# A change to a kernel

A Trainium2 kernel in Tile. Each change is traced through the code before it is run; then its result is given, and at the end why.

## The reference

~~~python
import jax, jax.numpy as jnp
from jax import lax
import numpy as np
D_MODEL = 1024
BATCH = 1
SEQ = 4096
DEPTH = 1
DEC_BATCH = 1
DEC_SEQ = 64
PAST_LEN = 1024
CHUNK = 64
SUB = 16
N_SUB = CHUNK // SUB
GLA_HEADS = 4
GLA_V = D_MODEL // 2
GLA_K = GLA_V // 2
GLA_DK = GLA_K // GLA_HEADS
GLA_DV = GLA_V // GLA_HEADS
GATE_RANK = 16
GATE_TAU = 16.0
HGRN_HEADS = 4
HGRN_W = D_MODEL - GLA_V
HGRN_D = HGRN_W // HGRN_HEADS
D_MIX = GLA_V + HGRN_W
IN_SPLITS = (GLA_K, GLA_K, GLA_V, GLA_V, GATE_RANK, HGRN_W, HGRN_W, HGRN_W, HGRN_W)
IN_COLS = sum(IN_SPLITS)
EPS = 1e-6
kernel_name = 'hymba_gla_hgrn2_stream_step'
def rms_norm(x, g):
    xf = x.astype(jnp.float32)
    y = xf * lax.rsqrt(jnp.mean(xf * xf, axis=-1, keepdims=True) + EPS)
    return (y * g.astype(jnp.float32)).astype(x.dtype)
def chunked_gla(q, k, v, g, s0):
    B, T, H, K = q.shape
    V = v.shape[-1]
    out_dtype = v.dtype
    pad = (-T) % CHUNK
    n = (T + pad) // CHUNK
    def to_chunks(a):
        a = jnp.pad(a.astype(jnp.float32), ((0, 0), (0, pad), (0, 0), (0, 0)))
        return a.reshape(B, n, CHUNK, H, a.shape[-1]).transpose(1, 0, 3, 2, 4)
    pos = jnp.arange(CHUNK)
    off_mask = pos[None, None, :] < (jnp.arange(N_SUB) * SUB)[:, None, None]
    diag_mask = jnp.tril(jnp.ones((SUB, SUB), dtype=bool))[:, :, None]
    def step(S, inp):
        qc, kc, vc, gc = inp
        b = jnp.cumsum(gc, axis=2)
        o_inter = jnp.einsum('bhck,bhkv->bhcv', qc * jnp.exp(b), S)
        qs = qc.reshape(B, H, N_SUB, SUB, K)
        ks = kc.reshape(B, H, N_SUB, SUB, K)
        vs = vc.reshape(B, H, N_SUB, SUB, V)
        bs = b.reshape(B, H, N_SUB, SUB, K)
        r = bs[:, :, :, 0] - gc.reshape(B, H, N_SUB, SUB, K)[:, :, :, 0]
        q_off = qs * jnp.exp(bs - r[:, :, :, None])
        k_off = kc[:, :, None] * jnp.exp(jnp.minimum(r[:, :, :, None] - b[:, :, None], 0.0))
        a_off = jnp.where(off_mask, jnp.einsum('bhnlk,bhnsk->bhnls', q_off, k_off), 0.0)
        diff = bs[:, :, :, :, None] - bs[:, :, :, None]
        decay = jnp.exp(jnp.where(diag_mask, diff, -jnp.inf))
        a_diag = jnp.einsum('bhntsk,bhnsk->bhnts', qs[:, :, :, :, None] * decay, ks)
        o_intra = (jnp.einsum('bhnls,bhsv->bhnlv', a_off, vc)
                   + jnp.einsum('bhnts,bhnsv->bhntv', a_diag, vs))
        b_last = b[:, :, -1]
        S_new = (S * jnp.exp(b_last)[..., None]
                 + jnp.einsum('bhck,bhcv->bhkv', kc * jnp.exp(b_last[:, :, None] - b), vc))
        return S_new, o_inter + o_intra.reshape(B, H, CHUNK, V)
    S, o = lax.scan(step, s0.astype(jnp.float32),
                    (to_chunks(q), to_chunks(k), to_chunks(v), to_chunks(g)))
    o = o.transpose(1, 0, 3, 2, 4).reshape(B, n * CHUNK, H, V)[:, :T]
    return o.astype(out_dtype), S
def mixer_layer(x, c, s_gla, s_hgrn, w_ada, b_ada, g_pre, w_in, w_alpha, b_alpha,
                g_on_gla, lb, g_on_hgrn, w_out, g_post):
    B, T, _ = x.shape
    mod = jnp.einsum('bd,de->be', c, w_ada) + b_ada
    shift, scale, gate = jnp.split(mod, 3, axis=-1)
    h = rms_norm(x, g_pre) * (1 + scale[:, None]) + shift[:, None]
    p = jnp.einsum('btd,de->bte', h, w_in)
    q_a, k_a, v_a, z_a, a_lr, q_h, f_h, i_h, z_h = jnp.split(
        p, np.cumsum(IN_SPLITS)[:-1].tolist(), axis=-1)
    log_alpha = jax.nn.log_sigmoid(
        (jnp.einsum('btr,rk->btk', a_lr, w_alpha) + b_alpha).astype(jnp.float32)) / GATE_TAU
    o_a, s_a = chunked_gla(
        q_a.reshape(B, T, GLA_HEADS, GLA_DK) * GLA_DK ** -0.5,
        k_a.reshape(B, T, GLA_HEADS, GLA_DK),
        v_a.reshape(B, T, GLA_HEADS, GLA_DV),
        log_alpha.reshape(B, T, GLA_HEADS, GLA_DK), s_gla)
    f = lb + (1.0 - lb) * jax.nn.sigmoid(f_h.astype(jnp.float32))
    o_h, s_h = chunked_gla(
        jax.nn.silu(q_h).reshape(B, T, HGRN_HEADS, HGRN_D),
        (1.0 - f).reshape(B, T, HGRN_HEADS, HGRN_D),
        i_h.reshape(B, T, HGRN_HEADS, HGRN_D),
        jnp.log(f).reshape(B, T, HGRN_HEADS, HGRN_D), s_hgrn)
    o_a = rms_norm(o_a, g_on_gla).reshape(B, T, GLA_V) * jax.nn.silu(z_a)
    o_h = rms_norm(o_h, g_on_hgrn).reshape(B, T, HGRN_W) * jax.nn.silu(z_h)
    o = jnp.einsum('bte,ed->btd', jnp.concatenate([o_a, o_h], axis=-1), w_out)
    y = x + gate[:, None] * rms_norm(o, g_post)
    return y, s_a, s_h
def setup_inputs(seed: int = 0) -> dict:
    key = jax.random.key(seed)
    ks = jax.random.split(key, 20)
    nrm = jax.random.normal
    f32 = jnp.float32
    return {
        'x_prompt': nrm(ks[0], (BATCH, SEQ, D_MODEL), f32),
        'x_sample': nrm(ks[1], (DEC_BATCH, DEC_SEQ, D_MODEL), f32),
        'c_prompt': nrm(ks[2], (BATCH, D_MODEL), f32),
        'c_sample': nrm(ks[3], (DEC_BATCH, D_MODEL), f32),
        'state_gla': 0.3 * nrm(ks[4], (DEPTH, DEC_BATCH, GLA_HEADS, GLA_DK, GLA_DV), f32),
        'state_hgrn': 0.3 * nrm(ks[5], (DEPTH, DEC_BATCH, HGRN_HEADS, HGRN_D, HGRN_D), f32),
        'w_ada': 0.5 * D_MODEL ** -0.5 * nrm(ks[6], (DEPTH, D_MODEL, 3 * D_MODEL), f32),
        'b_ada': 0.02 * nrm(ks[7], (DEPTH, 3 * D_MODEL), f32),
        'g_pre': 1.0 + 0.05 * nrm(ks[8], (DEPTH, D_MODEL), f32),
        'w_in': D_MODEL ** -0.5 * nrm(ks[9], (DEPTH, D_MODEL, IN_COLS), f32),
        'w_alpha': GATE_RANK ** -0.5 * nrm(ks[10], (DEPTH, GATE_RANK, GLA_K), f32),
        'b_alpha': 0.1 * nrm(ks[11], (DEPTH, GLA_K), f32),
        'g_onorm_gla': 1.0 + 0.05 * nrm(ks[12], (DEPTH, GLA_DV), f32),
        'hgrn_lb_logits': 0.3 * nrm(ks[13], (DEPTH + 1, HGRN_W), f32),
        'g_onorm_hgrn': 1.0 + 0.05 * nrm(ks[14], (DEPTH, HGRN_D), f32),
        'w_out': D_MIX ** -0.5 * nrm(ks[15], (DEPTH, D_MIX, D_MODEL), f32),
        'g_post': 1.0 + 0.05 * nrm(ks[16], (DEPTH, D_MODEL), f32),
    }
def reference(x_prompt, x_sample, c_prompt, c_sample, state_gla, state_hgrn, w_ada, b_ada, g_pre,
              w_in, w_alpha, b_alpha, g_onorm_gla, hgrn_lb_logits, g_onorm_hgrn, w_out, g_post):
    lower_bounds = jnp.cumsum(jax.nn.softmax(hgrn_lb_logits.astype(jnp.float32), axis=0), axis=0)
    bp = x_prompt.shape[0]
    zero_gla = jnp.zeros((bp, GLA_HEADS, GLA_DK, GLA_DV), jnp.float32)
    zero_hgrn = jnp.zeros((bp, HGRN_HEADS, HGRN_D, HGRN_D), jnp.float32)
    yp, ys = x_prompt, x_sample
    gla_p, hgrn_p, gla_s, hgrn_s = [], [], [], []
    for l in range(DEPTH):
        wl = (w_ada[l], b_ada[l], g_pre[l], w_in[l], w_alpha[l], b_alpha[l], g_onorm_gla[l],
              lower_bounds[l], g_onorm_hgrn[l], w_out[l], g_post[l])
        yp, sa, sh = mixer_layer(yp, c_prompt, zero_gla, zero_hgrn, *wl)
        gla_p.append(sa)
        hgrn_p.append(sh)
        ys, sa, sh = mixer_layer(ys, c_sample, state_gla[l], state_hgrn[l], *wl)
        gla_s.append(sa)
        hgrn_s.append(sh)
    new_gla_prompt = jnp.stack(gla_p).astype(x_prompt.dtype)
    new_hgrn_prompt = jnp.stack(hgrn_p).astype(x_prompt.dtype)
    new_gla_sample = jnp.stack(gla_s).astype(state_gla.dtype)
    new_hgrn_sample = jnp.stack(hgrn_s).astype(state_hgrn.dtype)
    return (yp, ys, new_gla_prompt, new_hgrn_prompt, new_gla_sample, new_hgrn_sample)
_drawn_inputs = setup_inputs
def setup_inputs(seed=0):
    import zlib
    import numpy as np
    out = dict(_drawn_inputs(seed))
    spreads = {}
    factors = {'state_gla': 2.837, 'state_hgrn': 6.958, 'g_onorm_gla': 3.762, 'g_onorm_hgrn': 3.771}
    for name, (base, spread) in spreads.items():
        noise = np.random.default_rng([zlib.crc32(name.encode()), seed]).standard_normal(out[name].shape)
        drawn = base * np.exp(spread * noise) if base else spread * noise
        out[name] = __import__('jax').numpy.asarray(drawn.astype(out[name].dtype))
    for name, factor in factors.items():
        out[name] = (out[name] * factor).astype(out[name].dtype)
    return out
~~~

## The kernel

This version passes the check below. Parts that the changes do not touch are left out, as marked.

~~~python
from contextlib import ExitStack
import concourse.bass as bass
import concourse.tile as tile
from concourse import mybir
F32 = mybir.dt.float32
F32R = mybir.dt.float32r
I32 = mybir.dt.int32
U8 = mybir.dt.uint8
AF = mybir.ActivationFunctionType
ALU = mybir.AluOpType
PSUM = bass.MemoryType.PSUM
DRAM = bass.MemoryType.DRAM
P = 128
D = 1024
KT = D // P
GROUP = 256
EPS = 1e-6
TAU = 16.0
C_QA, C_VA, C_ZA, C_AL, C_QH, C_FH, C_IH, C_ZH = 0, 512, 1024, 1536, 1552, 2064, 2576, 3088
NLOW = 5
class Kernel:
    def __init__(self, ctx, tc, t):
        self.ctx, self.tc, self.nc, self.t = ctx, tc, tc.nc, t
        self.seq = t["x_prompt"].shape[1]
        self.dec = t["x_sample"].shape[1]
        n = self.seq // GROUP
        self.groups = []
        for g in range(n):
            tl = [("p", g * GROUP + j * P, P, j * P) for j in range(GROUP // P)]
            if g == n - 1:
                tl.append(("s", 0, self.dec, GROUP))
            self.groups.append(tl)
        self.ng = n
    def pool(self, ctx, name, bufs=1, space=None):
        kw = {} if space is None else {"space": space}
        return ctx.enter_context(self.tc.tile_pool(name=name, bufs=bufs, **kw))
    BANKS = {"pj": 3, "tp": 1, "at": 2, "o": 1, "ms": 1}
    def ps(self, tag):
        return self.pp.tile([P, 512], F32, name=f"ps_{tag}", bufs=self.BANKS[tag])
    def tokens(self, g):
        return sum(r for _, _, r, _ in self.groups[g])
    def rstd(self, ms, n):
        nc = self.nc
        r, w = ms.shape[0], ms.shape[1]
        yt = self.small.tile([P, 4], F32, name="nwt_y")
        ut = self.small.tile([P, 4], F32, name="nwt_u")
        y, u = yt[:r, :w], ut[:r, :w]
        yi = yt.bitcast(I32)[:r, :w]
        nc.vector.tensor_scalar(ms, ms, 1.0 / n, EPS, ALU.mult, ALU.add)
        nc.vector.tensor_scalar(yi, ms.bitcast(I32), 1, None, ALU.logical_shift_right)
        nc.vector.tensor_scalar(yi, yi, -1.0, float(0x5F3759DF), ALU.mult, ALU.add)
        for _ in range(3):
            nc.vector.scalar_tensor_tensor(u, y, -0.5, y, ALU.mult, ALU.mult)
            nc.vector.tensor_tensor(u, u, ms, ALU.mult)
            nc.vector.scalar_tensor_tensor(y, u, 1.5, y, ALU.add, ALU.mult)
        return y
    def split(self, hi, lo, src):
        self.nc.scalar.copy(hi, src)
        self.nc.vector.tensor_tensor(lo, src, hi.bitcast(F32), ALU.subtract)
    def load_w(self, kt, pieces, tag="wu", stage=None):
        nc = self.nc
        w = sum(n for _, n in pieces)
        st = stage() if stage else self.wstage.tile([P, 528], F32, name="wst")
        o = 0
        for c, n in pieces:
            nc.sync.dma_start(st[:, o : o + n], self.t["w_in"][0, kt * P : (kt + 1) * P, c : c + n])
            o += n
        u = self.wunit(tag)
        self.split(u[:, :w], u[:, w : 2 * w], st[:, :w])
        return u[:, : 2 * w].rearrange("p (two c) -> p two c", two=2)
    def wunit(self, tag):
        return self.wpool.tile([P, 1056 if tag == "wv" else 1024], F32R, name=tag, bufs=8 if tag == "wv" else 16)
    def setup(self):
        nc, t, ctx = self.nc, self.t, self.ctx
        c = self.pool(ctx, "const")
        self.small = self.pool(ctx, "small", 4)
# ... lines 77 to 84 left out
        for g, tl in enumerate(self.groups):
            self.h_d.append(dram.tile([P, KT, self.tokens(g)], F32, name=f"h_d{g}"))
            self.oa_d.append([dram.tile([r, 512], F32, name=f"oa_d{g}_{j}") for j, (_, _, r, _) in enumerate(tl)])
            self.oh_d.append([dram.tile([r, 512], F32, name=f"oh_d{g}_{j}") for j, (_, _, r, _) in enumerate(tl)])
        self.gate_d = dram.tile([2, D], F32, name="gate_d")
        self.gate_p = dram.tile([8, 512], F32, name="gate_p")
        nc.scalar.preload_act_table_set("natural_log_exp_and_others")
        self.ident = c.tile([P, P], F32, name="ident")
        self.col = col = c.tile([P, 52], F32, name="col")
        self.c4 = c.tile([P, KT, 4], F32R, name="c4")
        self.gs = c.tile([P, KT, 2], F32, name="gs")
        self.sh = c.tile([P, KT, 2], F32, name="sh")
        self.mask = c.tile([P, NLOW, 64], U8, name="mask")
        self.dmask = c.tile([P, 2, 64], F32, name="dmask")
        self.balpha = col[:, 40:42]
        self.lb = c.tile([P, 4], F32, name="lb")
        self.oml = c.tile([P, 4], F32, name="oml")
        self.wal = c.tile([80, 256], F32R, name="wal")
        self.ats = [c.tile([P, 80], F32R, name=f"at{i}") for i in range(3)]
        with ExitStack() as s:
            one = self.pool(s, "setup")
            ap = self.pool(s, "ada", 3)
            rows = one.tile([52, P], F32, name="rows")
            v = lambda a: a.rearrange("(k p) -> k p", p=P)
            nc.sync.dma_start(rows[0:8], v(t["c_prompt"][0]))
            nc.sync.dma_start(rows[8:16], v(t["c_sample"][0]))
            nc.sync.dma_start(self.ident, t["ident"])
            pr = self.ps("tp")
            nc.tensor.transpose(pr[:, :16], rows[:16], self.ident[:16, :16])
            nc.vector.tensor_copy(col[:, :16], pr[:, :16])
            cT = col[:, 0:16].rearrange("p (s k) -> p k s", s=2)
            self.split(self.c4[:, :, 0:2], self.c4[:, :, 2:4], cT)
# ... lines 117 to 126 left out
            make = lambda n: ap.tile([P, D], F32R, name=n, bufs=3)
            for i, e in enumerate((1, 0)):
                pas = self.ada(lambda: ap.tile([P, D], F32, name="ada_st", bufs=4), make, e * D)
                am = ap.tile([4, D], F32, name="am", bufs=1)
# ... lines 131 to 135 left out
                m4 = ap.tile([P, KT, 4], F32, name="m4", bufs=1)
# ... lines 137 to 145 left out
    def setup_late(self):
# ... lines 147 to 153 left out
        nc.scalar.activation(e0, e0, AF.Exp)
        nc.vector.tensor_tensor(mx, e0[:, 0:4], e0[:, 4:8], ALU.add)
        nc.vector.reciprocal(mx, mx)
        nc.vector.tensor_tensor(self.lb, e0[:, 0:4], mx, ALU.mult)
        nc.vector.tensor_scalar(self.oml, self.lb, -1.0, 1.0, ALU.mult, ALU.add)
        war = self.etile()[:80, :256]
        nc.gpsimd.memset(war, 0.0)
        for i in range(3):
            nc.sync.dma_start(war[32 * i : 32 * i + 16], t["w_alpha"][0])
        wa = self.wal
        nc.vector.tensor_copy(wa, war)
        nc.vector.tensor_tensor(wa[32:64], war[32:64], wa[32:64].bitcast(F32), ALU.subtract)
        for a in self.ats:
            nc.gpsimd.memset(a.bitcast(F32), 0.0)
        m32 = self.etile().bitcast(I32)[:, : NLOW * 64].rearrange("p (l j) -> p l j", l=NLOW)
        nc.sync.dma_start(m32, t["mask"])
        nc.gpsimd.tensor_copy(self.mask, m32)
        nc.sync.dma_start(self.dmask, t["dmask"])
    def ada(self, stage, make, c0):
        nc = self.nc
        pas = [self.ps("pj") for _ in range(2)]
        for kt in range(KT):
            st = stage()
            nc.sync.dma_start(st, self.t["w_ada"][0, kt * P : (kt + 1) * P, c0 : c0 + D])
            hi, lo = make("ogh"), make("ogl")
            self.split(hi, lo, st)
            for i, u in enumerate((hi, lo)):
                for n in range(2):
                    nc.tensor.matmul(
                        pas[n][:4], self.c4[:, kt, :], u[:, n * 512 : n * 512 + 512],
                        start=kt == 0 and i == 0, stop=kt == KT - 1 and i == 1,
                    )
        return pas
    def gate_rows(self):
        nc, t = self.nc, self.t
        sts = [self.xp.tile([P, D], F32, name="xt", bufs=2) for _ in range(2)]
        slots = [st[:, i * 512 : i * 512 + 512] for st in sts for i in range(2)]
        LOAD, SPLIT = 3, 4
# ... lines 192 to 229 left out
    def x_begin(self, g):
        self.xs = {}
        for j in range(2):
            self.x_norm(g, j)
    def x_norm(self, g, j):
        nc, t = self.nc, self.t
        kind, r0, r, _ = self.groups[g][j]
        xt = self.xp.tile([P, D], F32, name="xt", bufs=2)
        junk = self.etile() if j == 2 else self.hp.tile([P, 2, GROUP], F32, name="hf", bufs=4).rearrange("p k c -> p (k c)")
        junk = junk.bitcast(mybir.dt.bfloat16)
        ss = self.small.tile([P, 1], F32, name="x_ss")
        src = t["x_prompt"] if kind == "p" else t["x_sample"]
# ... lines 242 to 246 left out
    def x_turn(self, g):
        nc = self.nc
        tl = self.groups[g]
        T = self.tokens(g)
        self.hf = hf = [self.hp.tile([P, 2, T], F32, name="hf", bufs=4) for _ in range(4)]
# ... lines 252 to 277 left out
    def load_hf(self, g):
        self.hf = [self.hp.tile([P, 2, self.tokens(g)], F32, name="hf", bufs=4) for _ in range(4)]
        for i in range(4):
            self.nc.sync.dma_start(self.hf[i], self.h_d[g][:, 2 * i : 2 * i + 2, :])
    def split_h(self):
        out = []
        T = self.hf[0].shape[2]
        for i in range(4):
            hi = self.hp.tile([P, 2, T], F32R, name="hh", bufs=5)
            lo = self.hp.tile([P, 2, T], F32R, name="hl", bufs=5)
            self.split(hi, lo, self.hf[i])
            out.append((hi, lo))
        return lambda k: (out[k // 2][0][:, k % 2, :], out[k // 2][1][:, k % 2, :])
    def proj_feat(self, ps, W, c0, h, T):
        n = 3 * KT
        i = 0
        for kt in range(KT):
            hi, lo = h(kt)
            wh, wl = W[kt][:, 0, c0 : c0 + P], W[kt][:, 1, c0 : c0 + P]
            for a, b in ((wh, hi), (wh, lo), (wl, hi)):
                self.nc.tensor.matmul(ps[:, :T], a, b, start=i == 0, stop=i == n - 1)
                i += 1
    def proj_tok(self, ps, W, c0, c1, h, o, r):
        n = 3 * KT
        i = 0
        for kt in range(KT):
            hi, lo = h(kt)
            hi, lo = hi[:, o : o + r], lo[:, o : o + r]
            wh, wl = W[kt][:, 0, c0:c1], W[kt][:, 1, c0:c1]
            for a, b in ((hi, wh), (hi, wl), (lo, wh)):
                self.nc.tensor.matmul(ps[:r, : c1 - c0], a, b, start=i == 0, stop=i == n - 1)
                i += 1
            if kt == 3:
                yield
    def attend(self, X, Q, K, F, rest, vs, S, CL, C, G, NS, done):
        nc, ap = self.nc, self.ap
        hf = CL // 2
        VG = C * G
        NH = VG * NS
        L = CL.bit_length() - 1
        Fv = F.rearrange("p g (j two) -> p g two j", two=2)
        Fe, Fo = Fv[:, :, 0, :], Fv[:, :, 1, :]
        def over_s(a):
            return a.unsqueeze(1).to_broadcast([P, NS, *a.shape[1:]])
        nc.vector.tensor_tensor(X[:, :, :, 2, :hf], X[:, :, :, 1, :hf], over_s(Fo), ALU.mult)
        if rest is None:
            A = ap.tile([P, C * 4, CL], F32, name="A", bufs=1)[:CL]
            T_tile = lambda l, n: ap.tile([P, VG, n], F32, name=f"T{l}", tag=f"T{2 - l % 2}", bufs=1)
        else:
            A = rest[:CL, : 4 * CL].rearrange("p (h t) -> p h t", t=CL)
            o_T = lambda n: 4 * CL + VG * (CL - 2 * n)
            T_tile = lambda l, n: rest[:, o_T(n) : o_T(n) + VG * n].rearrange("p (g b) -> p g b", b=n)
        for pr in range(NH // 2):
            pa = self.ps("at")[:CL, : 6 * hf].rearrange("p (h q j) -> p h q j", h=2, q=3)
            if NS == 2:
                nc.tensor.matmul(pa, K[:, pr, :], X[:, :, pr, :, :hf], start=True, stop=True)
            else:
                for i in range(2):
                    nc.tensor.matmul(
                        pa[:, i], K[:, 2 * pr + i, :], X[:, 0, 2 * pr + i, :, :hf], start=True, stop=True
                    )
            Av = A[:, 2 * pr : 2 * pr + 2, :].rearrange("p h (j two) -> p h two j", two=2)
            for i in range(2):
                nc.vector.tensor_tensor(Av[:, i], pa[:, i, 0:2, :], self.dmask[:CL, :, :hf], ALU.mult)
            nc.vector.copy_predicated(
                Av[:, :, 1, :], self.mask[:CL, 0, :hf].unsqueeze(1).to_broadcast([CL, 2, hf]), pa[:, :, 2, :]
            )
            if pr % 2 == 1:
                yield
        Ke = K.rearrange("p g (j two) -> p g two j", two=2)[:, :, 0, :]
        nc.vector.tensor_tensor(Ke, Ke, Fo, ALU.mult)
        Qv = Q[:, :, :, :CL].rearrange("p s g (j two) -> p s g two j", two=2)
        nc.vector.tensor_tensor(Qv[:, :, :, 1, :], X[:, :, :, 2, :hf], over_s(Fe), ALU.mult)
        nc.vector.tensor_tensor(Qv[:, :, :, 0, :], X[:, :, :, 0, :hf], over_s(Fe), ALU.mult)
        T = T_tile(1, hf)
        nc.vector.tensor_tensor(T, Fe, Fo, ALU.mult)
        yield
        for l in range(1, L):
            m = 1 << l
            nb = CL // (2 * m)
            Q2 = Q[:, :, :, :CL].rearrange("p s g (b two m) -> p s g b two m", two=2, m=m)[:, :, :, :, 1, :]
            K1 = K.rearrange("p g (b two m) -> p g b two m", two=2, m=m)[:, :, :, 0, :]
            pa = self.ps("at")[:CL, : NH * hf].rearrange("p (h j) -> p h j", h=NH)
            if m < 32:
                for g in range(VG):
                    nc.tensor.matmul(
                        pa[:, g * NS : (g + 1) * NS, :].rearrange("p s (b m) -> p s b m", m=m),
                        K[:, g, :], Q2[:, :, g], start=True, stop=True,
                    )
            else:
                for b in range(nb):
                    s0 = 2 * m * b
                    for g in range(VG):
# ... lines 371 to 373 left out
                        )
            Tv = T.rearrange("p g (b two) -> p g two b", two=2)
            Tf, Ts = Tv[:, :, 0, :], Tv[:, :, 1, :]
            Tfb = Tf.unsqueeze(3).to_broadcast([P, VG, nb, m])
            nc.vector.tensor_tensor(K1, K1, Ts.unsqueeze(3).to_broadcast([P, VG, nb, m]), ALU.mult)
            if NS == 1:
                nc.vector.tensor_tensor(Q2[:, 0], Q2[:, 0], Tfb, ALU.mult)
            else:
                for s in range(NS):
                    q = Q2[64 * s : 64 * s + 64, s]
                    nc.vector.tensor_tensor(q, q, Tfb[64 * s : 64 * s + 64], ALU.mult)
            Tn = T_tile(l + 1, nb)
            nc.vector.tensor_tensor(Tn, Tf, Ts, ALU.mult)
            T = Tn
            if m < 32:
                nc.vector.copy_predicated(
                    A.rearrange("p h (b two m) -> p h b two m", two=2, m=m)[:, :, :, 1, :],
                    self.mask[:CL, l, :hf].rearrange("p (b m) -> p b m", m=m).unsqueeze(1)
                    .to_broadcast([CL, NH, nb, m]),
                    pa.rearrange("p h (b m) -> p h b m", m=m),
                )
            else:
                for b in range(nb):
                    s0 = 2 * m * b
                    nc.scalar.copy(
                        A[s0 : s0 + m, :, s0 + m : s0 + 2 * m], pa[s0 : s0 + m, :, b * m : (b + 1) * m]
                    )
            yield
        w = P // NS
        for c in range(C):
            St = S[0]
            pk = self.ps("tp")[:CL, : G * P].rearrange("p (g k) -> p g k", g=G)
            for g in range(G):
                nc.tensor.transpose(pk[:, g, :], K[:, c * G + g, :], self.ident)
            kT = ap.tile([P, G, P], F32, name="kT", bufs=1)
# ... lines 409 to 418 left out
            junk = ap.tile([P, P], mybir.dt.bfloat16, name="sq", bufs=1)[:CL]
            ss = self.small.tile([P, 4], F32, name="o_ss")[:CL]
# ... lines 421 to 431 left out
            Sn = ap.tile([P, G, P], F32, name="S", bufs=2)
            if St is None:
                nc.vector.tensor_copy(Sn, pd)
            else:
                for g in range(G):
                    nc.vector.scalar_tensor_tensor(
                        Sn[:, g, :], St[:, g, :], T[:, c * G + g, 0:1], pd[:, g, :], ALU.mult, ALU.add
                    )
            S[0] = Sn
# ... lines 441 to 443 left out
    @staticmethod
    def state_ap(a, G, NS):
        return a[0, 0].rearrange("(g s) k v -> (s k) g v", s=NS)
    def open_recurrence(self, ctx):
        nc = self.nc
        self.ap = self.pool(ctx, "rec")
        self.Xg = self.ap.tile([P, 8, 3, 64], F32, name="Xg")
        self.Qg = self.ap.tile([P, 8, P], F32, name="Qg")
        for a in (self.Xg, self.Qg):
            nc.gpsimd.memset(a[0:64, 4:], 0.0)
            nc.gpsimd.memset(a[64:128, :4], 0.0)
    def rec_tiles(self, tl, G, NS):
        nc = self.nc
        out = []
        for C, CL in ((2, P), (1, self.dec))[: len(tl) - 1]:
            n = C * G * NS
            if C == 2:
                X, Q, A = self.Xg, self.Qg, None
                K = self.ap.tile([P, C, G, CL], F32, name=f"K{G}", tag="K", bufs=2)
                F = self.ap.tile([P, C, G, CL], F32, name=f"F{G}", tag="F", bufs=1)
            else:
                a, b = [self.xp.tile([P, D], F32, name="xt", bufs=2) for _ in range(2)]
                X = a[:, :384].rearrange("p (n q j) -> p n q j", q=3, j=32)
                Q = a[:, 384:640].rearrange("p (n t) -> p n t", t=64)
                K = a[:, 640 : 640 + G * CL].rearrange("p (c g t) -> p c g t", c=C, g=G)
                F = b[:, : G * CL].rearrange("p (c g t) -> p c g t", c=C, g=G)
                A = b[:, 256:]
                if NS == 2:
                    nc.gpsimd.memset(a[:, :640], 0.0)
            Xv = X[:, :n].rearrange("p (s c g) q j -> p s c g q j", s=NS, c=C)
            Qv = Q[:, :n].rearrange("p (s g) t -> p s g t", s=NS)
            out.append((C, CL, Xv, Qv, K, F, A))
        return out
    def proj_gla(self, g, h):
        nc = self.nc
        tl = self.groups[g]
        T = self.tokens(g)
        W = self.W1
        sets = self.rec_tiles(tl, 2, 2)
        o_of = (0, GROUP)
        for b in range(2):
            pq = self.ps("pj")
            self.proj_feat(pq, W["qk"], b * P, h, T)
            for (C, CL, X, _, _, _, _), o in zip(sets, o_of):
                for s in range(2):
                    rr = slice(64 * s, 64 * s + 64)
                    nc.scalar.activation(
                        X[rr, s, :, b, 0:2, :],
                        pq[rr, o : o + C * CL].rearrange("p (c j two) -> p c two j", c=C, two=2),
                        AF.Copy, scale=0.125,
                    )
            yield
        for b in range(2):
            pk = self.ps("pj")
            self.proj_feat(pk, W["qk"], 256 + b * P, h, T)
            for (C, CL, _, _, K, _, _), o in zip(sets, o_of):
# ... lines 500 to 502 left out
        def z_part(j, c0, c1, n):
            _, _, r, o = tl[j]
            pz = self.ps("pj")
            for _ in self.proj_tok(pz, W["z"], c0, c1, h, o, r):
                pass
            if c0 > 0:
                es.append(self.etile()[:r])
            e = es[j][:, c0 : c0 + n]
            nc.scalar.activation(e, pz[:r, :n], AF.Exp, scale=-1.0)
# ... lines 512 to 515 left out
        aT = self.ap.tile([80, T], F32R, name="aT", bufs=1)
        for j, (_, _, r, o) in enumerate(tl):
# ... lines 518 to 525 left out
        for j, (_, _, r, o) in enumerate(tl):
# ... lines 527 to 533 left out
        for j, (_, _, r, o) in enumerate(tl):
# ... lines 535 to 542 left out
            for b in range(2):
                pz = self.ps("pj")[:, :T]
                nc.tensor.matmul(pz, self.wal[:, b * P : (b + 1) * P], aT, start=True, stop=True)
                t1 = self.ap.tile([P, T], F32, name="g1", bufs=1)
                t2 = self.ap.tile([P, T], F32, name="g2", bufs=1)
# ... lines 548 to 560 left out
    def vtile(self, j):
        return self.ap.tile([P, 512], F32, name="v" if j < 2 else "vsm", bufs=2 if j < 2 else 1)
    def etile(self):
        return self.ep.tile([P, 512], F32, name="e", bufs=5)
    def attend_group(self, g, S, Ss, res, G, NS, scratch, out_p, out_s):
        nc = self.nc
        sets, vs, es = res
        def run(i):
            C, CL, X, Q, K, F, A = sets[i]
            j0 = 2 * i
            def done(c, po, rs):
                if es:
                    o = es[j0 + c]
                    for h in range(4):
                        oh = o[:, h * P : (h + 1) * P]
                        nc.vector.scalar_tensor_tensor(oh, po[:, h, :], rs[:, h : h + 1], oh, ALU.mult, ALU.mult)
                else:
                    o = self.etile()[:CL]
                    ov = o.rearrange("p (h v) -> p h v", h=4)
                    nc.vector.tensor_tensor(ov, po, rs.unsqueeze(2).to_broadcast([CL, 4, P]), ALU.mult)
                nc.sync.dma_start(scratch[g][j0 + c], o)
            yield from self.attend(
                X.rearrange("p s c g q j -> p s (c g) q j"), Q, K.rearrange("p c g t -> p (c g) t"),
                F.rearrange("p c g t -> p (c g) t"), A, vs[j0:], S if i == 0 else Ss, CL, C, G, NS, done,
            )
        main = run(0)
        if g < self.ng - 1:
            yield from main
            return
        sample = run(1)
        left = 2 + (self.dec.bit_length() - 2)
        for _ in main:
            if left > 0:
                next(sample)
                left -= 1
            yield
        assert left == 0
        nc.sync.dma_start(self.state_ap(out_p, G, NS), S[0])
        St = self.ap.tile([P, G, P], F32, name="S", bufs=2)
        nc.sync.dma_start(St, self.state_ap(Ss[0], G, NS))
        Ss[0] = St
        yield from sample
        nc.sync.dma_start(self.state_ap(out_s, G, NS), Ss[0])
    def proj_hgrn(self, g, h):
        nc = self.nc
        tl = self.groups[g]
        T = self.tokens(g)
        W = self.W2
        sets = self.rec_tiles(tl, 4, 1)
        o_of = (0, GROUP)
        for b in range(4):
            pq = self.ps("pj")
            self.proj_feat(pq, W["q"], b * P, h, T)
            sg = self.ap.tile([P, T], F32, name="g1" if b % 2 else "g2", bufs=1)
            nc.scalar.activation(sg, pq[:, :T], AF.Sigmoid)
            for (C, CL, X, _, _, _, _), o in zip(sets, o_of):
                two = lambda a: a[:, o : o + C * CL].rearrange("p (c j two) -> p c two j", c=C, two=2)
                nc.vector.tensor_tensor(X[:, 0, :, b, 0:2, :], two(pq), two(sg), ALU.mult)
            yield
        for b in range(4):
            pf = self.ps("pj")
            self.proj_feat(pf, W["f"], b * P, h, T)
            sg = self.ap.tile([P, T], F32, name="g1" if b % 2 else "g2", bufs=1)
            nc.scalar.activation(sg, pf[:, :T], AF.Sigmoid)
            for (C, CL, _, _, K, F, _), o in zip(sets, o_of):
                f, k = F[:, :, b, :], K[:, :, b, :]
                nc.vector.tensor_scalar(
                    f, sg[:, o : o + C * CL].rearrange("p (c t) -> p c t", c=C),
                    self.oml[:, b : b + 1], self.lb[:, b : b + 1], ALU.mult, ALU.add,
                )
                nc.vector.tensor_scalar(k, f, -1.0, 1.0, ALU.mult, ALU.add)
            yield
        vs = []
        for j, (_, _, r, o) in enumerate(tl):
            pv = self.ps("pj")
            yield from self.proj_tok(pv, W["i"], 0, 512, h, o, r)
            v = self.vtile(j)
            nc.scalar.copy(v[:r], pv[:r])
            vs.append(v)
            yield
        return sets, vs, []
    def z_tile(self, h, r, o):
        nc = self.nc
        pz = self.ps(self.z_bank)
        for _ in self.proj_tok(pz, self.W3["z"], 0, 512, h, o, r):
            yield
        e = self.etile()[:r]
        nc.scalar.activation(e, pz[:r], AF.Sigmoid)
        nc.vector.tensor_tensor(e, pz[:r], e, ALU.mult)
        self.zq.append(e)
        yield
    def load_wout(self):
        nc = self.nc
        Wo = []
        for kt in range(KT):
            gcol = self.col[:, 50 + kt // 4 : 51 + kt // 4]
            us = []
            for n in range(2):
                st = self.wstage.tile([P, 528], F32, name="wst")[:, :512]
# ... lines 660 to 666 left out
    def phase3(self, tiles, zgen):
        nc, t = self.nc, self.t
        with ExitStack() as s:
            one = self.pool(s, "p3one")
            ap = self.pool(s, "p3a")
            gg = one.tile([P, 2, D], F32, name="gg")
# ... lines 673 to 675 left out
            def load(i):
                g, j, (kind, r0, r, o) = tiles[i]
                og = ap.tile([P, D], F32, name="og", bufs=2)
                nc.sync.dma_start(og[:r, :512], self.oa_d[g][j])
                nc.sync.dma_start(og[:r, 512:], self.oh_d[g][j])
                xt = self.xp.tile([P, D], F32, name="xt", bufs=2)
                src = t["x_prompt"] if kind == "p" else t["x_sample"]
                nc.sync.dma_start(xt[:r], src[0, r0 : r0 + r, :])
                return og, xt
            def turn(i, og):
                r = tiles[i][2][2]
                e = self.zq.pop(0)
                nc.vector.tensor_tensor(og[:r, 512:], og[:r, 512:], e, ALU.mult)
                hi = ap.tile([P, D], F32R, name="ogh", bufs=2).rearrange("p (k c) -> p k c", k=KT)
                lo = ap.tile([P, D], F32R, name="ogl", bufs=2).rearrange("p (k c) -> p k c", k=KT)
                for q, tag in enumerate(("tp", "ms")):
                    pt = self.ps(tag).rearrange("p (k c) -> p k c", k=4)
                    for k in range(4):
                        nc.tensor.transpose(
                            pt[:, k, :r], og[:r, (4 * q + k) * P : (4 * q + k + 1) * P], self.ident[:r, :r]
                        )
                    self.split(hi[:, 4 * q : 4 * q + 4, :r], lo[:, 4 * q : 4 * q + 4, :r], pt[:, :, :r])
                return hi, lo
# ... lines 699 to 702 left out
            for i in range(n):
# ... lines 704 to 711 left out
                ss = self.small.tile([P, 2], F32, name="y_ss")[:r]
                y = ap.tile([P, D], F32, name="y", bufs=2)
# ... lines 714 to 733 left out
    def weave(main, sides):
        sides = [s for s in sides if s is not None]
        res = None
        while True:
            try:
                next(main)
            except StopIteration as e:
                res = e.value
                break
            for s in sides:
                next(s, None)
        for s in sides:
            for _ in s:
                pass
        return res
    def run(self):
# ... lines 750 to 752 left out
        with ExitStack() as rec:
# ... lines 754 to 763 left out
            }
            S, Ss = [None], [t["state_gla"]]
            side = None
            def prep_x(g):
                self.x_begin(g)
                yield
                yield from self.x_turn(g)
            def prep_h(g):
                self.load_hf(g)
                yield
            for g in range(ng):
                prep = prep_x(g + 1) if g + 1 < ng else prep_h(0)
                res = self.weave(self.proj_gla(g, h), [side, prep])
                h = self.split_h()
                side = self.attend_group(g, S, Ss, res, 2, 2, self.oa_d, t["new_gla_p"], t["new_gla_s"])
                for _ in range(3):
                    next(side)
            self.W2 = {
                "q": [self.load_w(k, [(C_QH, 512)]) for k in range(KT)],
                "f": [self.load_w(k, [(C_FH, 512)], "wv") for k in range(KT)],
                "i": [self.load_w(k, [(C_IH, 512)]) for k in range(KT)],
            }
            S, Ss = [None], [t["state_hgrn"]]
            gate = self.gate_rows()
            for g in range(ng):
                prep = prep_h((g + 1) % ng)
                res = self.weave(self.proj_hgrn(g, h), [side, prep, gate if g in (1, 2, 3) else None])
                h = self.split_h()
                side = self.attend_group(g, S, Ss, res, 4, 1, self.oh_d, t["new_hgrn_p"], t["new_hgrn_s"])
                for _ in range(3):
                    next(side)
            self.order3 = ["wv"] * 8 + ["wu"] * 8
            self.W3 = {"z": [self.load_w(k, [(C_ZH, 512)]) for k in range(KT)]}
# ... lines 797 to 800 left out
            def zrun():
                hh = h
                for i, (g, j, (_, _, r, o)) in enumerate(tiles):
                    if j == 0 and i > 0:
                        hh = self.split_h()
                    if j == 0 and g + 1 < ng:
                        self.load_hf(g + 1)
                    for _ in self.z_tile(hh, r, o):
                        yield 0
                    yield 1
            zg = zrun()
            def until(n):
                while len(self.zq) < n:
                    next(zg)
                    yield
            self.weave(until(4), [side])
        def zone():
            while True:
                if next(zg, None) is None:
                    return
                k = len(self.zq)
                while len(self.zq) == k:
                    if next(zg, None) is None:
                        return
                yield
        self.z_bank = "at"
        self.phase3(tiles, zone())
def hybrid_kernel(tc, t):
    with ExitStack() as ctx:
        Kernel(ctx, tc, t).run()
def shape_constants():
    import numpy as np
    s = np.arange(P)[:, None]
    j = np.arange(P // 2)[None, :]
    mask = np.stack(
        [((s // (2 << l) == j // (1 << l)) & (s % (2 << l) < (1 << l))) for l in range(NLOW)], axis=1
    ).astype(np.int32)
    dmask = np.stack([s == 2 * j, s == 2 * j + 1], axis=1).astype(np.float32)
    return {"mask": mask, "dmask": dmask, "ident": np.eye(P, dtype=np.float32)}
_INS = [
    "x_prompt", "x_sample", "c_prompt", "c_sample", "state_gla", "state_hgrn", "w_ada", "b_ada", "g_pre",
    "w_in", "w_alpha", "b_alpha", "g_onorm_gla", "hgrn_lb_logits", "g_onorm_hgrn", "w_out", "g_post",
]
def _outs(inputs):
    return [
        ("y_prompt", inputs["x_prompt"].shape),
        ("y_sample", inputs["x_sample"].shape),
        ("new_gla_p", (1, 1, 4, 64, 128)),
        ("new_hgrn_p", (1, 1, 4, 128, 128)),
        ("new_gla_s", (1, 1, 4, 64, 128)),
        ("new_hgrn_s", (1, 1, 4, 128, 128)),
    ]
def kernel(**inputs):
# ... lines 854 to 861 left out
    for n, a in {**data, **shape_constants()}.items():
        arrays[f"in_{n}_dram"] = a
        aps[n] = nc.dram_tensor(f"in_{n}_dram", a.shape, _mybir.dt.from_np(a.dtype), kind="ExternalInput").ap()
    outs = _outs(data)
    for n, shape in outs:
        aps[n] = nc.dram_tensor(f"out_{n}_dram", shape, F32, kind="ExternalOutput").ap()
# ... lines 868 to 872 left out
~~~

## The check

Each version is built for the chip and then run in the instruction-level simulator with its race detector on. The run must end, and the outputs must be finite and agree with the reference within bounds. A version can fail by a data race, a semaphore race, a deadlock, NaN or inf, wrong values, a read of memory that it has not written, or a refusal by the build. The simulator fills memory that was never written with NaN and refuses most reads of bytes that still belong to an earlier tile. Tile gives a tile its slot at its first write; tiles of one tag take their slots in the order in which the code first writes them, while other ready work may be reordered; a deadlock over slots is found when the kernel is built.

## Change 1, to the kernel above

~~~diff
--- before.py
+++ after.py
@@ -17,7 +17,7 @@
 EPS = 1e-6
 TAU = 16.0
 C_QA, C_VA, C_ZA, C_AL, C_QH, C_FH, C_IH, C_ZH = 0, 512, 1024, 1536, 1552, 2064, 2576, 3088
-NLOW = 5
+NLOW = 4
 class Kernel:
     def __init__(self, ctx, tc, t):
         self.ctx, self.tc, self.nc, self.t = ctx, tc, tc.nc, t
@@ -95,7 +95,8 @@
         self.gs = c.tile([P, KT, 2], F32, name="gs")
         self.sh = c.tile([P, KT, 2], F32, name="sh")
         self.mask = c.tile([P, NLOW, 64], U8, name="mask")
-        self.dmask = c.tile([P, 2, 64], F32, name="dmask")
+        self.pair = c.tile([P, 64, 2], F32, name="pair")
+        self.even = c.tile([P, 1], F32, name="even")
         self.balpha = col[:, 40:42]
         self.lb = c.tile([P, 4], F32, name="lb")
         self.oml = c.tile([P, 4], F32, name="oml")
@@ -168,7 +169,8 @@
         m32 = self.etile().bitcast(I32)[:, : NLOW * 64].rearrange("p (l j) -> p l j", l=NLOW)
         nc.sync.dma_start(m32, t["mask"])
         nc.gpsimd.tensor_copy(self.mask, m32)
-        nc.sync.dma_start(self.dmask, t["dmask"])
+        nc.sync.dma_start(self.pair, t["pair"])
+        nc.sync.dma_start(self.even, t["even"])
     def ada(self, stage, make, c0):
         nc = self.nc
         pas = [self.ps("pj") for _ in range(2)]
@@ -317,38 +319,57 @@
         L = CL.bit_length() - 1
         Fv = F.rearrange("p g (j two) -> p g two j", two=2)
         Fe, Fo = Fv[:, :, 0, :], Fv[:, :, 1, :]
-        def over_s(a):
-            return a.unsqueeze(1).to_broadcast([P, NS, *a.shape[1:]])
-        nc.vector.tensor_tensor(X[:, :, :, 2, :hf], X[:, :, :, 1, :hf], over_s(Fo), ALU.mult)
         if rest is None:
-            A = ap.tile([P, C * 4, CL], F32, name="A", bufs=1)[:CL]
+            Af = ap.tile([P, C * 4, CL], F32, name="A", bufs=1)
             T_tile = lambda l, n: ap.tile([P, VG, n], F32, name=f"T{l}", tag=f"T{2 - l % 2}", bufs=1)
         else:
-            A = rest[:CL, : 4 * CL].rearrange("p (h t) -> p h t", t=CL)
+            Af = rest[:, : 4 * CL].rearrange("p (h t) -> p h t", t=CL)
             o_T = lambda n: 4 * CL + VG * (CL - 2 * n)
             T_tile = lambda l, n: rest[:, o_T(n) : o_T(n) + VG * n].rearrange("p (g b) -> p g b", b=n)
-        for pr in range(NH // 2):
-            pa = self.ps("at")[:CL, : 6 * hf].rearrange("p (h q j) -> p h q j", h=2, q=3)
-            if NS == 2:
-                nc.tensor.matmul(pa, K[:, pr, :], X[:, :, pr, :, :hf], start=True, stop=True)
-            else:
-                for i in range(2):
-                    nc.tensor.matmul(
-                        pa[:, i], K[:, 2 * pr + i, :], X[:, 0, 2 * pr + i, :, :hf], start=True, stop=True
-                    )
-            Av = A[:, 2 * pr : 2 * pr + 2, :].rearrange("p h (j two) -> p h two j", two=2)
-            for i in range(2):
-                nc.vector.tensor_tensor(Av[:, i], pa[:, i, 0:2, :], self.dmask[:CL, :, :hf], ALU.mult)
-            nc.vector.copy_predicated(
-                Av[:, :, 1, :], self.mask[:CL, 0, :hf].unsqueeze(1).to_broadcast([CL, 2, hf]), pa[:, :, 2, :]
+        A = Af[:CL]
+        def two(a):
+            return a.rearrange("p g (j two) -> p g two j", two=2)
+        q = X[:, :VG]
+        D0 = Af[:, :VG]
+        D1 = X[:, VG : 2 * VG] if NS == 2 else Q[:, 0, :, :CL]
+        dd = self.small.tile([P, 4, 8], F32, name="dd", bufs=2)[:CL, :, :NH]
+        qo, Ke = two(q)[:, :, 1], two(K)[:, :, 0]
+        def turn(src, dst):
+            for c in range(0, VG, 4):
+                n = min(4, VG - c)
+                pt = self.ps("at")[:CL, : n * P]
+                for i in range(n):
+                    nc.tensor.transpose(pt[:, i * P : (i + 1) * P], src[:, c + i, :], self.ident)
+                nc.vector.tensor_reduce(
+                    dst[:, c * NS : (c + n) * NS], pt.rearrange("p (h k) -> p h k", k=P // NS),
+                    mybir.AxisListType.X, ALU.add,
+                )
+        nc.vector.tensor_tensor(D0, q, K, ALU.mult)
+        yield
+        turn(D0, dd[:, 0])
+        nc.vector.tensor_tensor(qo, qo, Fo, ALU.mult)
+        nc.vector.tensor_tensor(two(D1)[:, :, 0], qo, Ke, ALU.mult)
+        yield
+        turn(D1, dd[:, 1])
+        even = self.even[:CL]
+        nc.vector.tensor_scalar(dd[:, 2], dd[:, 0], even, None, ALU.mult)
+        nc.vector.tensor_tensor(dd[:, 0], dd[:, 0], dd[:, 2], ALU.subtract)
+        nc.vector.scalar_tensor_tensor(dd[:, 3], dd[:, 1], even, dd[:, 0], ALU.mult, ALU.add)
+        nc.vector.tensor_tensor(
+            A.rearrange("p h (j two) -> p h j two", two=2),
+            self.pair[:CL, :hf, :].unsqueeze(1).to_broadcast([CL, NH, hf, 2]),
+            dd[:, 2:4].rearrange("p two h -> p h two").unsqueeze(2).to_broadcast([CL, NH, hf, 2]),
+            ALU.mult,
+        )
+        yield
+        nc.vector.tensor_tensor(Ke, Ke, Fo, ALU.mult)
+        for s in range(NS):
+            rr = slice(64 * s, 64 * s + 64) if NS == 2 else slice(0, P)
+            nc.vector.tensor_tensor(
+                Q[rr, s, :, :CL].rearrange("p g (j two) -> p g j two", two=2),
+                q[rr].rearrange("p g (j two) -> p g j two", two=2),
+                Fe[rr].unsqueeze(3).to_broadcast([rr.stop - rr.start, VG, hf, 2]), ALU.mult,
             )
-            if pr % 2 == 1:
-                yield
-        Ke = K.rearrange("p g (j two) -> p g two j", two=2)[:, :, 0, :]
-        nc.vector.tensor_tensor(Ke, Ke, Fo, ALU.mult)
-        Qv = Q[:, :, :, :CL].rearrange("p s g (j two) -> p s g two j", two=2)
-        nc.vector.tensor_tensor(Qv[:, :, :, 1, :], X[:, :, :, 2, :hf], over_s(Fe), ALU.mult)
-        nc.vector.tensor_tensor(Qv[:, :, :, 0, :], X[:, :, :, 0, :hf], over_s(Fe), ALU.mult)
         T = T_tile(1, hf)
         nc.vector.tensor_tensor(T, Fe, Fo, ALU.mult)
         yield
@@ -388,7 +409,7 @@
             if m < 32:
                 nc.vector.copy_predicated(
                     A.rearrange("p h (b two m) -> p h b two m", two=2, m=m)[:, :, :, 1, :],
-                    self.mask[:CL, l, :hf].rearrange("p (b m) -> p b m", m=m).unsqueeze(1)
+                    self.mask[:CL, l - 1, :hf].rearrange("p (b m) -> p b m", m=m).unsqueeze(1)
                     .to_broadcast([CL, NH, nb, m]),
                     pa.rearrange("p h (b m) -> p h b m", m=m),
                 )
@@ -447,11 +468,11 @@
     def open_recurrence(self, ctx):
         nc = self.nc
         self.ap = self.pool(ctx, "rec")
-        self.Xg = self.ap.tile([P, 8, 3, 64], F32, name="Xg")
+        self.Xg = self.ap.tile([P, 8, P], F32, name="Xg")
         self.Qg = self.ap.tile([P, 8, P], F32, name="Qg")
-        for a in (self.Xg, self.Qg):
-            nc.gpsimd.memset(a[0:64, 4:], 0.0)
-            nc.gpsimd.memset(a[64:128, :4], 0.0)
+        nc.gpsimd.memset(self.Xg[:, 4:], 0.0)
+        nc.gpsimd.memset(self.Qg[0:64, 4:], 0.0)
+        nc.gpsimd.memset(self.Qg[64:128, :4], 0.0)
     def rec_tiles(self, tl, G, NS):
         nc = self.nc
         out = []
@@ -463,16 +484,14 @@
                 F = self.ap.tile([P, C, G, CL], F32, name=f"F{G}", tag="F", bufs=1)
             else:
                 a, b = [self.xp.tile([P, D], F32, name="xt", bufs=2) for _ in range(2)]
-                X = a[:, :384].rearrange("p (n q j) -> p n q j", q=3, j=32)
-                Q = a[:, 384:640].rearrange("p (n t) -> p n t", t=64)
-                K = a[:, 640 : 640 + G * CL].rearrange("p (c g t) -> p c g t", c=C, g=G)
+                X = a[:, :256].rearrange("p (n t) -> p n t", t=64)
+                Q = a[:, 256:512].rearrange("p (n t) -> p n t", t=64)
+                K = a[:, 512 : 512 + G * CL].rearrange("p (c g t) -> p c g t", c=C, g=G)
                 F = b[:, : G * CL].rearrange("p (c g t) -> p c g t", c=C, g=G)
                 A = b[:, 256:]
-                if NS == 2:
-                    nc.gpsimd.memset(a[:, :640], 0.0)
-            Xv = X[:, :n].rearrange("p (s c g) q j -> p s c g q j", s=NS, c=C)
+                nc.gpsimd.memset(a[:, :512], 0.0)
             Qv = Q[:, :n].rearrange("p (s g) t -> p s g t", s=NS)
-            out.append((C, CL, Xv, Qv, K, F, A))
+            out.append((C, CL, X, Qv, K, F, A))
         return out
     def proj_gla(self, g, h):
         nc = self.nc
@@ -485,13 +504,9 @@
             pq = self.ps("pj")
             self.proj_feat(pq, W["qk"], b * P, h, T)
             for (C, CL, X, _, _, _, _), o in zip(sets, o_of):
-                for s in range(2):
-                    rr = slice(64 * s, 64 * s + 64)
-                    nc.scalar.activation(
-                        X[rr, s, :, b, 0:2, :],
-                        pq[rr, o : o + C * CL].rearrange("p (c j two) -> p c two j", c=C, two=2),
-                        AF.Copy, scale=0.125,
-                    )
+                nc.scalar.activation(
+                    X[:, b : 2 * C : 2], pq[:, o : o + C * CL].rearrange("p (c t) -> p c t", c=C), AF.Copy, scale=0.125
+                )
             yield
         for b in range(2):
             pk = self.ps("pj")
@@ -580,7 +595,7 @@
                     nc.vector.tensor_tensor(ov, po, rs.unsqueeze(2).to_broadcast([CL, 4, P]), ALU.mult)
                 nc.sync.dma_start(scratch[g][j0 + c], o)
             yield from self.attend(
-                X.rearrange("p s c g q j -> p s (c g) q j"), Q, K.rearrange("p c g t -> p (c g) t"),
+                X, Q, K.rearrange("p c g t -> p (c g) t"),
                 F.rearrange("p c g t -> p (c g) t"), A, vs[j0:], S if i == 0 else Ss, CL, C, G, NS, done,
             )
         main = run(0)
@@ -588,7 +603,7 @@
             yield from main
             return
         sample = run(1)
-        left = 2 + (self.dec.bit_length() - 2)
+        left = 4 + (self.dec.bit_length() - 2)
         for _ in main:
             if left > 0:
                 next(sample)
@@ -614,8 +629,8 @@
             sg = self.ap.tile([P, T], F32, name="g1" if b % 2 else "g2", bufs=1)
             nc.scalar.activation(sg, pq[:, :T], AF.Sigmoid)
             for (C, CL, X, _, _, _, _), o in zip(sets, o_of):
-                two = lambda a: a[:, o : o + C * CL].rearrange("p (c j two) -> p c two j", c=C, two=2)
-                nc.vector.tensor_tensor(X[:, 0, :, b, 0:2, :], two(pq), two(sg), ALU.mult)
+                part = lambda a: a[:, o : o + C * CL].rearrange("p (c t) -> p c t", c=C)
+                nc.vector.tensor_tensor(X[:, b : 4 * C : 4], part(pq), part(sg), ALU.mult)
             yield
         for b in range(4):
             pf = self.ps("pj")
@@ -833,10 +848,11 @@
     s = np.arange(P)[:, None]
     j = np.arange(P // 2)[None, :]
     mask = np.stack(
-        [((s // (2 << l) == j // (1 << l)) & (s % (2 << l) < (1 << l))) for l in range(NLOW)], axis=1
+        [((s // (2 << l) == j // (1 << l)) & (s % (2 << l) < (1 << l))) for l in range(1, NLOW + 1)], axis=1
     ).astype(np.int32)
-    dmask = np.stack([s == 2 * j, s == 2 * j + 1], axis=1).astype(np.float32)
-    return {"mask": mask, "dmask": dmask, "ident": np.eye(P, dtype=np.float32)}
+    i = np.arange(2)[None, None, :]
+    pair = ((s[..., None] // 2 == j[..., None]) & (s[..., None] % 2 <= i)).astype(np.float32)
+    return {"mask": mask, "pair": pair, "even": (s % 2 == 0).astype(np.float32), "ident": np.eye(P, dtype=np.float32)}
 _INS = [
     "x_prompt", "x_sample", "c_prompt", "c_sample", "state_gla", "state_hgrn", "w_ada", "b_ada", "g_pre",
     "w_in", "w_alpha", "b_alpha", "g_onorm_gla", "hgrn_lb_logits", "g_onorm_hgrn", "w_out", "g_post",
~~~

### Trace

1. Hunks in order:
- `NLOW` 5 to 4: mask tile and mask staging shrink to 4 rows.
- Constants: `dmask` becomes `pair` [128,64,2] and `even` [128,1], in pool const.
- `setup_late`: two DMAs fill `pair` and `even`.
- `attend`, first level: the three-part X product, the "at" matmuls and `copy_predicated` give way to `D0`, `D1`, "at" transposes, reductions into `dd` (pool small, 2 buffers), a product into A, then Q. Yields change.
- `attend`, later levels: mask index `l - 1`.
- `open_recurrence`: `Xg` is [P,8,128] and its memsets change.
- `rec_tiles`: sample offsets in `a`, memset of 512 columns, plain `X` returned.
- `proj_gla` and `proj_hgrn`: q is written to `X[:, b : G*C : G]`.
- `attend_group`: X is passed unchanged, and `left` starts from 4.
- `shape_constants`: mask over l = 1..4, plus `pair` and `even`.

2. Masks. `range(1, NLOW + 1)` gives rows 0..3 for l = 1..4. The levels with `m < 32` are exactly l = 1..4 (m = 2, 4, 8, 16), read at `l - 1` = 0..3. For CL = 128, L = 7, so l = 5 and 6 take the scalar-copy branch and read no mask. For CL = 64, L = 6 and l = 5 does the same. The staging view `: NLOW * 64` has 256 columns of 512. Indices agree.

3. New names. `pair` and `even` come from `shape_constants` under those names and are looped into `aps` by `for n, a in {**data, **shape_constants()}.items()`. Shapes (128,64,2) and (128,1) match the tiles. Both are DMA-written in `setup_late`; its left-out lines decide nothing here, and Tile orders the reads behind the DMAs. `dmask` has no remaining printed reader.

4. Shapes of the q write. GLA with C = 2: `X[:, b : 4 : 2]` has slots b and b+2, which is index c*2+b, as K's `(c g)` has. HGRN: `X[:, b : 8 : 4]` has slots b and b+4. Sample: one slot each, with X [P,4,64]. The source `p (c t) -> p c t` matches. The sample layout in `a` is X 0..255, Q 256..511, and K from 512 to 640 (GLA) or 768 (HGRN), inside 1024.

5. Does the diagonal arithmetic hold? `D0` = q*K at column t, taken before Ke changes. The transpose puts t on partitions, and the reduction over `k=P // NS` gives heads in order g*NS+s, the order of `pa[:, g * NS : (g + 1) * NS, :]`. Even columns of `D1` hold qo*Fo*Ke, landing on partition s = 2j. `dd[:,2]` is the even part of d0. `dd[:,3]` is d1 on even s and d0 on odd s. With `pair` (s//2 == j and s%2 <= i), column 2j gets q_e·k_e at s = 2j; column 2j+1 gets the cross term at s = 2j and q_o·k_o at s = 2j+1. This is the required 2x2 block.

6. Are odd columns of `D1` ever unwritten? For NS = 2 they are `X[:, VG:2*VG]`: `Xg[:, 4:]` zeroed by memset, or the sample's `a` zeroed to 512. For NS = 1 they are Q. `Qg` halves are either memset or written by the GLA groups, and sample Q is memset. The values are finite, and the factor `even` = 0 removes them on odd partitions. No NaN enters.

7. Legality. `tensor_tensor` operands `D0`, q and K are in SBUF and start at one partition. In the Q write both inputs start at `rr.start`, 0 or 64, so the same quadrant. The Trainium skill warns on PSUM about two engines in one bank at once; each "at" tile is one bank, and Tile orders the PE transposes before the vector reduction. The transposes fill n*128 <= 512 fp32 columns, one bank. Scalar operand `even` is an fp32 [CL,1]. The broadcast product has three free dimensions. `dd` adds 2 x 128 B while `Xg` shrinks from 6144 to 4096 B, so space falls.

8. A and `D0` share `Af`. Transposes read `Af[:, :VG]` before the `pair` product writes `A = Af[:CL]`, in program order, so the dependency is tracked. VG = 8 fits 8 slots; for the sample VG is 2 or 4 of 4. At most two `dd` tiles are live together (main and sample), and two slots exist.

9. Q update. `Q[rr, s]` = q*Fe, where odd q already carries Fo. This equals the old X2*Fe and X0*Fe. Halves not written in GLA remain zero. Algebraically right, provided q still holds this group's data.

10. Is q still intact at that moment? Yields in new `attend`: first after `D0`, second after the `D1` product, third after the A product, and fourth after Ke, Q and `T = T_tile(1, hf)`. Old prompt yields: pr = 1, pr = 3, then one after Q and T, so three in all. The driver in `run` prints `for _ in range(3): next(side)` for both the GLA and the HGRN loop, and the diff has no hunk there.

11. Hand run, g = 0, GLA. Next 1: `D0`. Next 2: turn `D0`, qo *= Fo, `D1`. Next 3: turn `D1`, A. The generator is paused before `nc.vector.tensor_tensor(Ke, Ke, Fo, ALU.mult)` and the Q loop. Then g = 1: `self.weave(self.proj_gla(g, h), [side, prep])`. `weave` runs `next(main)` first. `proj_gla` calls `rec_tiles`, which hands out `X = self.Xg`, a single tile and not a rotating one. For b = 0 it then writes `X[:, 0 : 4 : 2]`, slots 0 and 2, and yields. Only now does `next(s, None)` resume side 0, which reads `q[rr]` from `Xg`.

12. Follow the bytes. Slots 0 and 2 contain group 1's q for block 0, without the Fo factor on odd columns. Group 0's `Qg` slots for block 0 (both chunks) receive group 1's q times group 0's Fe. Slots 1 and 3 are still group 0's, since b = 1 is written at the second `next(main)`. Every level l >= 1 and the inter-chunk output then use the wrong q for heads 0 and 1. Tile keeps program order of the accesses, so this is no race: write after read and read after write are both ordered, with the wrong program order.

13. Other transitions. Middle trip g = 7 to 8 behaves the same. At GLA's last group, `proj_hgrn(0)` writes `X[:, 0 : 8 : 4]` before side's fourth step, so slots 0 and 4 change; GLA's q slot 0 (chunk 0, block 0) is hit. HGRN group g loses slots 0 and 4 (head 0, both chunks) to group g+1. The last HGRN group has no following projection. Its sample X lives in `a`, not in `Xg`, so the sample q is untouched.

14. Other moved reads. F (one buffer) is still read by side at its fourth step. HGRN rewrites F only after four q yields, so that read comes first. K has two buffers. In `attend_group`, `left = 4 + (dec.bit_length() - 2)` = 4 + 5 = 9 sample steps; main has 4 + 6 plus the chunk steps, at least 10, so `assert left == 0` holds. That count itself confirms four yields before the levels.

15. Weighing. No build refusal, unwritten read or cycle over slots appears in the printed lines. The lost q in steps 10 to 12 occurs on every schedule, for two GLA heads and one HGRN head across nearly all of the prompt, and the values stay finite. States do not use q, but `y_prompt` does, through `oa_d` and `oh_d`. RMS normalisation does not hide an unrelated q. The forecast is finite but wrong values in the prompt output.

Verdict before the run: it gives wrong values (chance of passing: 4 in 100).

### Result

The version gave wrong values.

~~~text
output 0 (1, 4096, 1024): relative error 2.916e-01 (under 2e-2 is asked for); farthest at (0, 3773, 760): -0.46388524770736694 for 4.815260887145996
output 1 (1, 64, 1024): relative error 7.977e-07 (under 2e-2 is asked for); farthest at (0, 59, 130): -1.5008777379989624 for -1.5008890628814697
output 2 (1, 1, 4, 64, 128): relative error 1.043e-06 (under 2e-2 is asked for); farthest at (0, 0, 1, 29, 1): -34.14448165893555 for -34.14459991455078
output 3 (1, 1, 4, 128, 128): relative error 1.055e-06 (under 2e-2 is asked for); farthest at (0, 0, 0, 94, 63): -2.4323158264160156 for -2.432325601577759
output 4 (1, 1, 4, 64, 128): relative error 9.671e-07 (under 2e-2 is asked for); farthest at (0, 0, 2, 17, 3): -9.161434173583984 for -9.161571502685547
output 5 (1, 1, 4, 128, 128): relative error 1.058e-06 (under 2e-2 is asked for); farthest at (0, 0, 0, 61, 34): 0.5761646628379822 for 0.5761713981628418
~~~

## Trying a fix

Steps 10 to 13 found it: `range(3)` leaves the Q loop until after the next projection has written `Xg`. Hence output 0's 2.916e-01, with outputs 1 to 5 near 1e-6: sample q and states escape. Both `run` loops need a fourth step before `weave`.

~~~diff
--- before.py
+++ after.py
@@ -792,5 +792,5 @@
                 h = self.split_h()
                 side = self.attend_group(g, S, Ss, res, 2, 2, self.oa_d, t["new_gla_p"], t["new_gla_s"])
-                for _ in range(3):
+                for _ in range(4):
                     next(side)
             self.W2 = {
@@ -806,5 +806,5 @@
                 h = self.split_h()
                 side = self.attend_group(g, S, Ss, res, 4, 1, self.oh_d, t["new_hgrn_p"], t["new_hgrn_s"])
-                for _ in range(3):
+                for _ in range(4):
                     next(side)
             self.order3 = ["wv"] * 8 + ["wu"] * 8
~~~

Four steps end after `T = T_tile(1, hf)`, where the old three ended, so the last read of `Xg` precedes the next projection's writes. In the last group four sample steps run too; five of `left` remain for main's six level yields, so `assert left == 0` holds. No tile is added. The small risk is a slot cycle from the earlier sample steps, or an error in another prompt term that the wrong q hid. Chance of passing: 95 in 100.

The patched version passed the check.

The pass confirms that one more step at both hand-offs is enough, and that `left` and the slots survive it; the patched version was not run on a chip. The patch cures the fault and keeps the whole change. It gives up only the weaving of the Q step with the next projection, which the kernel before the change did not have either. The two hunks ran together, so neither is proven alone.

## Why change 1 failed

The deciding rule is that Tile keeps conflicting accesses to the same bytes in the order in which the generators issue them, so no race exists to report. A chip executing that order would compute the same wrong values. Before the change, the third yield of `attend` on a prompt group came after T, when X had been read for the last time; that place and the driver's count of three together protected the single `Xg`.

The trace in hindsight. Steps 10 to 12 decided it, and they hold. The result supports steps 2 to 9: output 1, the sample output, bears on the masks, the `pair` and `even` arithmetic and the sample layout; the states agree too, but they read neither A nor q. The patched version passes with the same lines for the prompt. Step 14 leaned on left-out chunk yields only above its bound of 10, and step 3 noted left-out lines of `setup_late` without resting on them.

To carry over. When a change adds or moves yields in a generator that a driver advances by a fixed count, recount which reads of a shared, non-rotating tile are complete at the hand-off, before the next producer writes it.
